# A change to a kernel

A Trainium2 kernel in Tile. Each change is traced through the code before it is run; then its result is given, and at the end why.

## The inputs

From the reference program:

~~~python
D_MODEL = 1024
BATCH = 1
SEQ = 256
DEPTH = 2
D_FF = 2816
EPS = 1e-6
NSA_HEADS = 8
NSA_KV_GROUPS = 2
HEAD_DIM = 64
NSA_WIDTH = NSA_HEADS * HEAD_DIM
KV_WIDTH = NSA_KV_GROUPS * HEAD_DIM
CMP_BLOCK = 32
CMP_STRIDE = 16
CMP_HIDDEN = 128
SLC_BLOCK = 64
RATIO = SLC_BLOCK // CMP_STRIDE
SLC_TOP_N = 16
WINDOW = 512
Q_BLOCK = 128
FORCE_BONUS = 1e4
CONV_WIDTH = 512
CONV_K = 3
IN_SIZES = (NSA_WIDTH, 3 * NSA_HEADS, KV_WIDTH, KV_WIDTH, KV_WIDTH, KV_WIDTH,
            KV_WIDTH, KV_WIDTH, CONV_WIDTH, CONV_WIDTH, CONV_WIDTH)
IN_COLS = sum(IN_SIZES)
IN_SPLITS = tuple(int(s) for s in np.cumsum(IN_SIZES)[:-1])
MIX_OUT = NSA_WIDTH + CONV_WIDTH
RWKV_HEAD = 64
RWKV_HEADS = D_MODEL // RWKV_HEAD
DECAY_LORA = 64
AAA_LORA = 64
GATE_LORA = 128
LNX_EPS = 64e-5
kernel_name = "hybrid_nsa_shortconv_rwkv7_macaron"
~~~

## The kernel

This version passes the check below. Parts that the changes do not touch are left out, as marked.

~~~python
from contextlib import ExitStack, contextmanager
from math import prod
import concourse.bass as bass
import concourse.tile as tile
from concourse import mybir
from concourse.masks import make_identity
F32 = mybir.dt.float32
F32R = mybir.dt.float32r
AF = mybir.ActivationFunctionType
ALU = mybir.AluOpType
AX = mybir.AxisListType.X
PSUM = bass.MemoryType.PSUM
P = 128
D = 1024
S = 256
# ... lines 16 to 22 left out
class Trunk:
# ... lines 24 to 29 left out
    ATT = "ffafaffafaffaaaafffaafffaafaaafaaafaafffaaafafafaffaffafffaafafafaafffaaafaaaafffffaffaafa"
    RE = 1
    VPIN = 5
    HSV = (0, 2, 3, 4, 7)
    HPIN = 1
    PRE = 14
    CA = 6
    CB = 11
    FILL = "vvvz-vvtvvvbvvvhth-vvvvtthvtvtvv-h-vv-h-"
# ... lines 39 to 45 stand in the diff
        pool = lambda name, bufs, **kw: es.enter_context(tc.tile_pool(name=name, bufs=bufs, **kw))
        self.const = pool("const", 1)
        self.nlo = 0
        self.lead = None
        self.raws = pool("raws", 4)
        self.up = pool("up", 18)
        self.bp = pool("bp", 8)
        self.xp = pool("xp", 4)
# ... lines 54 to 58 left out
        self.ident = self.const.tile([P, P], F32, name="ident")
        make_identity(self.nc, self.ident)
# ... lines 61 to 68 left out
    def bank(self):
        return self.ps_mm.tile([P, 512], F32, name="mm")
    def fbank(self):
        return self.ps_fl.tile([P, 512], F32, name="fl")
    def tbank(self):
        return self.ps_tr.tile([P, 512], F32, name="tr")
    def u(self, dt=F32):
        return self.up.tile([P, 1024], dt, name="u")
    def b8(self, dt=F32):
        return self.bp.tile([P, 2048], dt, name="b8")
    def b8k(self, dt=F32):
        return self.b8(dt)[:, :2048].rearrange("p (k s) -> p k s", s=S)
    def xn(self):
        return self.xp.tile([P, 1024], F32, name="xn")
    def sm(self, name, *shape, bufs=1):
        return self.small.tile([P] + list(shape), F32, name=name, bufs=bufs)
# ... lines 85 to 88 left out
    def pe_after(self, ins):
# ... lines 90 to 92 left out
        for i in traced[n:]:
            if i.engine == mybir.EngineType.PE:
                self.tc.add_manual_dep(i, ins.ins.name, mybir.DependencyInfo(
# ... lines 96 to 108 left out
    def paced(self, main, fill):
        for ins in main:
            step = object()
            with self.pe_after(ins) if ins is not None else ExitStack():
                step = next(fill, step)
    def packed(self):
        t = self.small.tile([P, 1296], F32, name="pk")
# ... lines 116 to 132 left out
    def gain_cols(self, name):
        nc = self.nc
        row, col, pt = self.xn()[0:KD, 0:P], self.sm("gcol", KD), self.tbank()
        nc.sync.dma_start(row, self.A[name].rearrange("(k p) -> k p", p=P))
        nc.tensor.transpose(pt[:, :KD], row, self.ident[0:KD, 0:KD])
        nc.vector.tensor_copy(col, pt[:, :KD])
        return col
    def hl_tiles(self):
        return [self.b8(F32R).rearrange("p (k i s) -> p k i s", k=4, i=2) for _ in range(2)]
    def hl(self, t, k, s=slice(0, S)):
        return tuple(t[k // 4][:, k % 4, i, s] for i in range(2))
    def norm_in(self, gname):
        hilo = []
        def start(m, first=False):
# ... lines 147 to 152 left out
            else:
                hi, lo = self.hT_split(self.pre_norm(m, g), hl, m)
                if m == 0:
                    self.held[:2] = hi.ins, lo.ins
                else:
                    self.later = [hi.ins, lo.ins, self.tail_of["pow"]]
# ... lines 159 to 165 left out
    def split(self, src, hi, lo):
        i = self.nc.scalar.activation(hi, src, AF.Copy)
        return i, self.nc.vector.tensor_sub(lo, src, hi.bitcast(F32))
    def split_u(self, src):
# ... lines 170 to 173 left out
        with ExitStack() as es:
            for i in behind:
                es.enter_context(self.tc.issue_after(i))
            return self.split_free(src)
    def split_free(self, src):
        n = src.shape[1]
        hi, lo = (self.u(F32R)[:, :n * src.shape[2]].rearrange("p (a b) -> p a b", a=n) for _ in range(2))
        self.nlo += 1
        if n == 1 and src.shape[2] == 512:
            if self.nlo % 3 == 0:
                self.nc.vector.tensor_copy(hi, src)
                self.nc.gpsimd.tensor_sub(lo, src, hi.bitcast(F32))
            else:
                self.split(src, hi, lo)
            return hi, lo
        pool = self.share and self.nlo % self.share == 0 and self.free < -4
        self.nc.scalar.activation(hi, src, AF.Copy)
        ax = 1 if n > 1 else 2
        m = src.shape[ax] // (2 if pool else 1)
        for i in range(0, src.shape[ax], m):
            c = (slice(None),) * ax + (slice(i, i + m),)
            (self.nc.gpsimd if pool else self.nc.vector).tensor_sub(lo[c], src[c], hi[c].bitcast(F32))
        return hi, lo
    def load_w(self, src, nk, pieces, transfers=1):
        raw = self.raws.tile([P, nk, src.shape[2]], F32, name="raw")
        n = nk // transfers
        for i in range(0, nk, n):
            self.nc.sync.dma_start(raw[:, i:i + n, :], src[:, i:i + n, :])
        n = nk // pieces
        out = []
        for i in range(pieces):
            hi, lo = self.split_u(raw[:, i * n:(i + 1) * n, :])
            out += [(hi[:, k, :], lo[:, k, :]) for k in range(n)]
        return out
    def cols(self, src, spans):
        raw = self.raws.tile([P, KD, sum(w for _, w in spans)], F32, name="raw")
        o = 0
        for c, w in spans:
            self.nc.sync.dma_start(raw[:, :, o:o + w], src[:, :, c:c + w])
            o += w
        return raw
    def split_cols(self, raw, c0, n):
        nk = min(KD, 1024 // n)
        out = []
        for k0 in range(0, KD, nk):
            hi, lo = self.split_u(raw[:, k0:k0 + nk, c0:c0 + n])
            out += [(hi[:, k, :], lo[:, k, :]) for k in range(nk)]
# ... lines 221 to 226 left out
    def rstd(self, ss):
        nc = self.nc
        r, r2 = self.sm("rstd", 1, bufs=8), self.sm("rstd2", 1, bufs=8)
        nc.scalar.activation(r, ss[1], AF.Identity, bias=ss[0])
        self.tail_of["pow"] = nc.gpsimd.tensor_tensor(r2, r, self.nhalf, op=ALU.pow).ins
        return r2
    def sum_in(self, ss, sq, src, scale, eps):
        s = self.sm("ss", 1, bufs=8)
        i = self.nc.scalar.activation(sq, src, AF.Square, scale=scale, accum_out=s)
        if not ss:
            e = self.sm("sse", 1, bufs=8)
            self.nc.vector.tensor_scalar(e, s, eps, None, op0=ALU.add)
            s = e
        ss.append(s)
        return i
    HALF = (slice(0, 512), slice(512, 1024))
    def pre_norm(self, m, g=None):
        nc = self.nc
        xn, xg = self.xn(), self.x[m] if g is None else self.xn()
        ss = []
        for sl in self.HALF:
            self.tail_of["sq"] = self.sum_in(ss, xn[:, sl], self.x[m][:, sl], 1.0 / 32, EPS).ins
            if g is not None:
                nc.vector.tensor_tensor(xg[:, sl], self.x[m][:, sl], g[:, sl], op=ALU.mult)
        r = self.rstd(ss)
        for sl in self.HALF:
            self.tail_of["xn"] = nc.vector.tensor_scalar(xn[:, sl], xg[:, sl], r, None, op0=ALU.mult).ins
        if m == 0 and g is not None:
            self.held, self.free = [self.tail_of[n] for n in ("sq", "xn", "pow")], 4
        return xn
    def transposed(self, src, n):
        pt = self.tbank()
        for j in range(n):
            t = self.nc.tensor.transpose(pt[:, j * P:(j + 1) * P], src[:, j * P:(j + 1) * P], self.ident)
        self.last_tr = t.ins
        return pt[:, :n * P].rearrange("p (a b) -> p a b", b=P)
    def hT_split(self, xn, t, m, g=None):
        for h in range(2):
            pt = self.transposed(xn[:, h * 512:(h + 1) * 512], 4)
            hi, lo = (t[h][:, :, i, m * P:(m + 1) * P] for i in range(2))
            if g is None:
                last = self.split(pt, hi, lo)
                continue
            for i in range(4):
                k = h * 4 + i
                self.nc.scalar.activation(hi[:, i], pt[:, i, :], AF.Copy, scale=g[:, k:k + 1])
                self.nc.vector.scalar_tensor_tensor(lo[:, i], pt[:, i, :], g[:, k:k + 1], hi[:, i].bitcast(F32),
                                                    op0=ALU.mult, op1=ALU.subtract)
        return last if g is None else None
    def post_norm(self, m, g, half):
        nc = self.nc
        c = 0.5 if half else 1.0
        t, sq, ss = self.xn(), self.xn(), []
        def take(b):
            sl = self.HALF[len(ss)]
            self.sum_in(ss, sq[:, sl], b, 1.0 / (32 * c), EPS / (c * c))
            r = self.rstd(ss) if len(ss) == 2 else None
            nc.vector.tensor_mul(t[:, sl], b, g[:, sl])
            if r is not None:
                for sl in self.HALF:
                    nc.vector.scalar_tensor_tensor(self.x[m][:, sl], t[:, sl], r, self.x[m][:, sl],
                                                   op0=ALU.mult, op1=ALU.add)
        return take
    def out_proj(self, w, a, order, split, gname, half, after, by_k=False):
# ... lines 291 to 317 left out
        for i, hh in steps:
# ... lines 319 to 356 left out
    def ffn_body(self, p, ht, after):
# ... lines 358 to 360 left out
        at = []
# ... lines 362 to 367 left out
        for j, src in enumerate((wg, wu)):
# ... lines 369 to 374 left out
        for m in range(2):
# ... lines 376 to 383 left out
            hi, lo = (t[:, 0:4, m * P:(m + 1) * P] for t in at[0])
            self.split(self.transposed(aa, 4), hi, lo)
        for kb in range(4, KF, 2):
# ... lines 387 to 391 left out
            for i in range(2):
                for raw, bank, dst in ((raws[0], self.fbank, sg), (raws[1], self.bank, aa)):
                    b, dst = bank(), dst[:, i * S:(i + 1) * S]
# ... lines 395 to 399 left out
            hi, lo = (t[:, kb % 8:kb % 8 + 2, :] for t in at[kb // 8])
            self.split(aa.rearrange("p (a b) -> p a b", b=S), hi, lo)
        for _ in self.out_proj(lambda k: wd[:, k:k + 2, :], a, list(range(KF)), 14, p + "_post_g", True, after):
# ... lines 403 to 406 left out
    def l0_body(self, ht, after):
        nc, A = self.nc, self.A
        self.share = self.SHQ
        V, T, G, SC = nc.vector, nc.tensor, nc.gpsimd, nc.scalar
        ident = self.ident
        H, NB = 8, 32
        BIG = 1e30
        pk = self.packed()
# ... lines 415 to 445 left out
        for k0 in range(0, KD, 3):
            n = min(3, KD - k0)
            hi, lo = (self.u(F32R)[:, :n * 280].rearrange("p (a b) -> p a b", a=n) for _ in range(2))
# ... lines 449 to 575 left out
        sums = [pk(3, H) for m in range(2)]
        cf = [pk(3, H) for m in range(2)]
        oa = [None, None]
        def combine(m, i, ob):
# ... lines 580 to 584 left out
            dst = oa[m][:, 0 if first else 1]
# ... lines 586 to 588 left out
        def attend(m):
# ... lines 590 to 595 left out
            nm = [self.sm("nm", H, bufs=4) for _ in range(2)]
            def scores(pieces):
                b = self.bank()
                sp = self.xn()
                s, pT = sp[:, :512], sp[:, 512:]
                for i in range(2):
                    br, h = pieces[i if m else 2 * i]
                    rows = slice(h // 4 * 64, h // 4 * 64 + 64)
                    self.mm3(b[:, i * S:(i + 1) * S], [q[rows, h % 4, m * P:(m + 1) * P] for q in qhl],
                             [k[rows, br, :] if m else k[rows, :, :P] for k in khl], True, True)
                for i, (br, h) in enumerate(pieces):
                    V.tensor_tensor_reduce(s[:, i * L:(i + 1) * L], b[:, i * L:(i + 1) * L], bias[0][:, h, S - L:],
                                           1.0, -3.0e38, ALU.add, ALU.max, nm[br][:, h:h + 1])
                h0, h1 = pieces[0][1], pieces[-1][1] + 1
                for br in sorted({br for br, _ in pieces}):
                    V.tensor_scalar(nm[br][:, h0:h1], nm[br][:, h0:h1], -1.0, None, op0=ALU.mult)
                for i, (br, h) in enumerate(pieces):
                    SC.activation(s[:, i * L:(i + 1) * L], s[:, i * L:(i + 1) * L], AF.Exp, bias=nm[br][:, h:h + 1],
                                  accum_out=sums[m][:, 1 + br, h:h + 1])
                return s, pT
            def turn(s, pT):
                SC.activation(pT.rearrange("p (a b) -> p a b", b=P), self.transposed(s, 4), AF.Copy)
            def apply(pieces, pT):
                for i, (br, h) in enumerate(pieces):
                    if br not in o:
                        o[br] = self.bank()
                    g = h // 4
                    for c in range(m + 1):
                        j = i * (m + 1) + c
                        T.matmul(o[br][:, h * 64:(h + 1) * 64], pT[:, j * P:(j + 1) * P],
# ... lines 626 to 639 left out
        def attend_cmp(m):
            sc = self.xn()[:, :H * NB].rearrange("p (h n) -> p h n", h=H)
            b = self.bank()
            for r in range(4):
                T.matmul(b[:, r * 2 * NB:(r + 1) * 2 * NB], qT[:, r, m * P:(m + 1) * P],
# ... lines 645 to 648 left out
            mx = self.sm("cmx", H, bufs=2)
            V.tensor_reduce(mx, sc, axis=AX, op=ALU.max)
            V.tensor_sub(sc, sc, mx[:, :, None].to_broadcast([P, H, NB]))
            SC.activation(sc, sc, AF.Exp)
            V.tensor_mul(sc, sc, cval[:, m:m + 1, :].to_broadcast([P, H, NB]))
            V.tensor_reduce(sums[m][:, 0, :], sc, axis=AX, op=ALU.add)
            V.tensor_scalar(sums[m][:, 0, :], sums[m][:, 0, :], 1e-30, None, op0=ALU.max)
            yield
            pT = self.xn()[:, :256]
            SC.activation(pT.rearrange("p (a b) -> p a b", b=P),
                          self.transposed(sc.rearrange("p h n -> p (h n)"), 2), AF.Copy)
            yield
            b = self.bank()
            for g in range(2):
                T.matmul(b[:, g * 256:(g + 1) * 256], pT[:, g * P:(g + 1) * P], vbd[g].rearrange("p a b -> p (a b)"),
# ... lines 664 to 666 left out
        def finish(m):
            s = (slice(None), slice(0, 4), slice(m * P, (m + 1) * P))
            self.split(self.transposed(oa[m][:, 0].rearrange("p a b -> p (a b)"), 4), mhi[s], mlo[s])
            yield
        def conv():
            for i0 in range(0, 4, 2):
                raws = [self.cols(win, [(1304 + s * 512 + i0 * P, 256)]) for s in (1, 2, 0)]
                for i in range(i0, i0 + 2):
                    cv = self.u()
                    cc, y, z = cv[:, 0:S], cv[:, S:2 * S], cv[:, 512:512 + S + 2]
                    G.memset(z[:, 0:2], 0.0)
                    for j in range(3):
                        w = self.split_cols(raws[j], (i - i0) * P, P)
                        b = self.fbank()[:, :S]
                        yield from gather(b, [(w[k], hh(k)) for k in range(KD)])
                        if j == 0:
                            SC.activation(cc, b, AF.Copy)
                        elif j == 1:
                            V.tensor_mul(z[:, 2:], b, cc)
                            SC.activation(y, z[:, 2:], AF.Identity, scale=ccol[:, i, 2:3], bias=ccol[:, i, 3:4])
                            V.scalar_tensor_tensor(y, z[:, 1:S + 1], ccol[:, i, 1:2], y, op0=ALU.mult, op1=ALU.add)
                            V.scalar_tensor_tensor(y, z[:, 0:S], ccol[:, i, 0:1], y, op0=ALU.mult, op1=ALU.add)
# ... lines 689 to 697 left out
        w1, w2, bias = {}, {}, []
        for _ in seq(queries(0), vals(0)):
# ... lines 700 to 706 left out
        for _ in seq(main, fill, mk):
# ... lines 708 to 714 left out
        for _ in seq(main, fill):
            pass
        for _ in self.out_proj(lambda k: wout[:, k:k + 2, :], a,
# ... lines 718 to 727 left out
    def l1_setup(self, st):
        nc, A = self.nc, self.A
        V, T, G = nc.vector, nc.tensor, nc.gpsimd
        st["g"] = self.gain("l1_mix_pre_g")
        rows = self.xn()
# ... lines 733 to 736 left out
        pk = st["pk"] = self.packed()
        cols = st["cols"] = pk(KD, 16)
        pt = self.tbank()
        for k in range(KD):
            T.transpose(pt[:, k * 12:k * 12 + 11], rows[0:11, k * P:(k + 1) * P], self.ident[0:11, 0:11])
        V.tensor_copy(cols[:, :, 0:11], pt[:, :96].rearrange("p (a b) -> p a b", b=12)[:, :, 0:11])
        V.tensor_scalar(cols[:, :, 12:14], cols[:, :, 6:8], 0.5, None, op0=ALU.mult)
        V.tensor_scalar(cols[:, :, 14:15], cols[:, :, 9:10], 0.5, None, op0=ALU.mult)
        V.tensor_scalar(cols[:, :, 15:16], cols[:, :, 9:10], -0.5, 1.0, op0=ALU.mult, op1=ALU.add)
# ... lines 746 to 749 left out
        for o, i in ((0, 1), (64, 4)):
            G.tensor_tensor(st["mda"][:, :, o:o + 64], st["da"][:, :, o:o + 64],
                            cols[:, :, i:i + 1].to_broadcast([P, KD, 64]), op=ALU.mult)
        st["hT"], st["xx"] = self.b8k(), self.b8k()
        st["xv"] = self.b8k()
    def l1_mixin(self, st, out, i, k, t0, n):
        self.nc.vector.scalar_tensor_tensor(out, st["xx"][:, k, t0:t0 + n], st["cols"][:, k, i:i + 1],
                                            st["hT"][:, k, t0:t0 + n], op0=ALU.mult, op1=ALU.add)
# ... lines 758 to 760 left out
    def l1_start(self, st, m):
        V, SC = self.nc.vector, self.nc.scalar
# ... lines 763 to 767 left out
        xn = self.pre_norm(m, st["g"])
        t0, t1 = max(1, m * P), (m + 1) * P
        for hh in range(2):
            ks = slice(hh * 4, hh * 4 + 4)
            pt = self.transposed(xn[:, hh * 512:(hh + 1) * 512], 4)
            SC.activation(hT[:, ks, m * P:(m + 1) * P], pt, AF.Copy)
            V.tensor_sub(xx[:, ks, t0:t1], hT[:, ks, t0 - 1:t1 - 1], hT[:, ks, t0:t1])
            if m == 0:
                V.tensor_scalar(xx[:, ks, 0:1], hT[:, ks, 0:1], -1.0, None, op0=ALU.mult)
# ... lines 777 to 781 left out
    def l1_body(self, st, after):
        nc, A = self.nc, self.A
        self.share = 3
        pk = st["pk"]
        V, T, G, SC = nc.vector, nc.tensor, nc.gpsimd, nc.scalar
        ident = self.ident
        NC, CH, C = 8, 4, 64
# ... lines 789 to 791 left out
        m4 = lambda t: t.rearrange("p (m s) -> p m s", m=CH)
        lo, hi = slice(0, 64), slice(64, 128)
        half = (lo, hi)
        ones = pk(1)
        V.memset(ones, 1.0)
        mask = pk(P)
        for ps in half:
            V.memset(mask[ps], 1.0)
            for o, op in ((0, ALU.is_gt), (64, ALU.is_ge)):
                G.affine_select(mask[ps, o:o + 64], mask[ps, o:o + 64], [[1, 64]], op, 0.0, 0, -1)
        rst = pk(CH * 65)
        V.memset(rst, 1.0)
        V.memset(rst[:, 0:CH * 65:65], 0.0)
        sel = self.small.tile([P, NC, 16], F32R, name="sel")
        sel1 = self.xn()[:, :NC * 16]
        V.memset(sel1, 0.0)
        for q in range(2):
            V.memset(sel1[half[q], q:q + 127:18], 1.0)
        SC.activation(sel, sel1.rearrange("p (c h) -> p c h", h=16), AF.Copy)
        hid, hg = pk(S), pk(S)
        vmean = pk(2, 16)
        def lora_da(m):
            b = self.bank()[:, :P]
            s = slice(m * P, (m + 1) * P)
            for k in range(KD):
                T.matmul(b, st["da"][:, k, :], hT[:, k, s], start=k == 0, stop=False)
            for k in range(KD):
                T.matmul(b, st["mda"][:, k, :], xx[:, k, s], start=False, stop=k == KD - 1)
            SC.activation(hid[lo, s], b[lo], AF.Tanh)
            SC.activation(hid[hi, s], b[hi], AF.Copy)
        VT, ZV = [], []
        def values(hh, m):
            if len(VT) == hh:
                VT.append(self.gains.tile([P, 2, 512], F32, name="gain"))
            b = self.bank()
            for k in range(KD):
                if k % 4 == 0 and (hh, k // 4) not in st["vraw"]:
                    self.l1_vraw(st, hh, k // 4)
                T.matmul(b, st["xv"][:, k, m * P:(m + 1) * P], st["vraw"][hh, k // 4][:, k % 4, :],
                         start=k == 0, stop=k == KD - 1)
# ... lines 832 to 856 stand in the diff
                for _ in g:
                    pass
# ... lines 859 to 865 stand in the diff
        lora_da(0)
        v = values(0, 0)
        for i in range(KD + 1):
            with self.tc.issue_after(self.last_tr) if i >= self.VPIN and self.last_tr is not None else ExitStack():
                next(v, None)
        lora_da(1)
        g1 = self.u().rearrange("p (k f) -> p k f", k=KD)
        nc.sync.dma_start(g1, self.kview("l1_w_g1"))
# ... lines 874 to 882 left out
        nc.sync.dma_start(lw2[lo, 0, :], A["l1_w_dec2"])
        nc.sync.dma_start(lw2[hi, 0, :], A["l1_w_a2"])
        nc.sync.dma_start(wg2, A["l1_w_g2"])
        def mixed(i):
            for hh in range(2):
                t = self.xn().rearrange("p (a b) -> p a b", b=S)
# ... lines 889 to 891 left out
        def xsplit(i):
            out = []
            for t in mixed(i):
                h_, l_ = self.split_u(t)
                out += [(h_[:, j, :], l_[:, j, :]) for j in range(4)]
            return out
        def sblock(ws, x):
            b = self.bank()
# ... lines 900 to 904 left out
        def mixes():
            for k in range(KD):
                if k % 4 == 0:
                    t = self.xn().rearrange("p (a b) -> p a b", b=S)
                self.l1_mixin(st, t[:, k % 4, :], 2, k, 0, S)
                if k % 4 == 3:
                    h_, l_ = self.split_u(t)
                    xk.extend((h_[:, j, :], l_[:, j, :]) for j in range(4))
# ... lines 913 to 920 left out
        for c in range(NC):
            b = sblock(rw.pop(c), xr)
            SC.activation(KR(c)[:, :, 64:128], m4(b), AF.Copy)
            for n in range(c + 1, min(c + 1 + self.RE, NC)):
# ... lines 925 to 933 left out
        gk = [self.b8()[:, :2048].rearrange("p (c j s) -> p c j s", c=4, j=CH) for _ in range(2)]
        self.share = 0
        ff = pk(NC, CH)
        hs = self.tbank()
        dt = self.gains.tile([P, 1024], F32, name="gain")
        dt4 = dt.rearrange("p (t j h) -> p t j h", j=2, h=16)
        AM = []
        def kstep(c, kw):
            pa, pb = self.xn(), self.xn()
# ... lines 943 to 947 left out
            cs = slice(c * P, (c + 1) * P)
            for ps, dst, o in ((lo, cz4[:, :, 1:], W0), (hi, m4(ta), A0)):
                b = self.fbank()
                T.matmul(b[:, :S], lw2[ps, 0, cs], hid[ps, :], start=True, stop=True)
                SC.activation(dst, m4(b[:, :S]), AF.Tanh, scale=0.5, bias=col(o))
            G.memset(cz4[:, :, 0:1], 0.0)
            G.tensor_scalar(cz4[:, :, 1:], cz4[:, :, 1:], 0.5, 0.5, op0=ALU.mult, op1=ALU.add)
            V.tensor_tensor_scan(cz, rst, cz, 0.0, ALU.mult, ALU.add)
            SC.activation(m4(ep), cz4[:, :, 1:], AF.Exp, scale=KAPPA)
            SC.activation(cz, cz, AF.Exp, scale=-KAPPA)
            G.tensor_scalar(ff[:, c, :], cz4[:, :, 64], 1.0, None, op0=ALU.mult)
            G.tensor_scalar(ku, ta, col(KA), col(KB), op0=ALU.mult, op1=ALU.add)
            V.scalar_tensor_tensor(ta, ta, 1.0, ep, op0=ALU.add, op1=ALU.mult)
            b = sblock(kw, xk)
            SC.activation(kr, b, AF.Copy, scale=col(KK))
            SC.activation(sp[:, :S], b, AF.Square, scale=col(KK))
            V.tensor_mul(ku, b, ku)
            kap, r = KR(c)[:, :, 0:64], KR(c)[:, :, 64:128]
            V.tensor_mul(kap, m4(kr), cz4[:, :, 0:64])
            V.tensor_mul(r, r, cz4[:, :, 1:])
            V.scalar_tensor_tensor(BK(c)[:, :, 0:64], m4(kr), 0.5, m4(ta), op0=ALU.mult, op1=ALU.mult)
            G.tensor_tensor(BK(c)[:, :, 64:128], m4(ku), m4(ep), op=ALU.mult)
            V.scalar_tensor_tensor(m4(sp[:, S:]), r, col(RK), BK(c)[:, :, 64:128], op0=ALU.mult, op1=ALU.mult)
            return sp
        hsp = self.b8(F32R).rearrange("p (a b s) -> p a b s", a=2, b=2)
        def head_sums(c):
            for i in range(2):
                t = T.matmul(hs[0:16, :], sel[:, c, :], hsp[:, c % 2, i], start=c + i == 0, stop=c + i == NC)
            return t.ins
        def head_split(c, sp):
            for o in (0, S):
                h_, l_ = (hsp[:, c % 2, i, o:o + S] for i in range(2))
                SC.activation(h_, sp[:, o:o + S], AF.Copy)
                (V if c in self.HSV else G).tensor_sub(l_, sp[:, o:o + S], h_.bitcast(F32))
        def gram(c):
            t = self.u().rearrange("p (q j s) -> p q j s", q=2, j=CH)
# ... lines 984 to 991 stand in the diff
                for h_ in range(2):
# ... lines 993 to 999 stand in the diff
                        else:
                            V.tensor_copy(dst, src)
        for c in range(NC):
            if c % 2 == 0:
                raw = self.cols(wk, [(c * P, 2 * P)])
            sp = kstep(c, self.split_cols(raw, (c % 2) * P, P))
            if c:
                gram(c - 1)
                head_sums(c - 1)
            head_split(c, sp)
            if c >= 6:
                self.l1_vraw(st, 0, c - 6)
        gram(NC - 1)
        last_hs = head_sums(NC - 1)
# ... lines 1014 to 1020 stand in the diff
        for j in range(2):
            T.transpose(pt[:, j * 16:j * 16 + 16], t16[0:16, j * P:(j + 1) * P], ident[0:16, 0:16])
        V.tensor_scalar(rnc, pt[:, 0:32], 1e-12, None, op0=ALU.max)
        V.reciprocal(rnc, rnc)
# ... lines 1025 to 1031 stand in the diff
            SC.activation(bon, b[:, 0:32].rearrange("p (m h) -> p m h", m=2), AF.Copy)
            yield
        XT, X1 = [], []
        def base():
            li, xi = self.xn(), self.xn()
            SC.activation(xi, ones.to_broadcast([P, 1024]), AF.Copy, scale=0.0)
            V.memset(xi[:, 0:1024:33], 1.0)
            V.transpose(li, dt)
            rni = pk(32)
            V.transpose(rni, rnc)
            l3 = li.rearrange("p (i j) -> p i j", j=32)
            V.tensor_mul(l3, l3, rni[:, :, None].to_broadcast([P, 32, 32]))
            x3 = xi.rearrange("p (i j) -> p i j", j=32)
            tm = self.xn()
            groups = ((V, 0, self.CA, 0), (V, self.CA, self.CB, 320), (G, self.CB, 32, 640))
            for j in range(31):
                n = 31 - j
                act = [(e, c0, min(j + 1, c1) - c0, tm[:, o:]) for e, c0, c1, o in groups if c0 <= j]
                act = [(e, x3[:, j + 1:, c0:c0 + w], x3[:, j:j + 1, c0:c0 + w].to_broadcast([P, n, w]),
                        l3[:, j + 1:, j:j + 1].to_broadcast([P, n, w]),
                        t[:, :n * w].rearrange("p (a b) -> p a b", b=w)) for e, c0, w, t in act]
                for e, _, row, col, t in act:
                    e.tensor_tensor(t, col, row, op=ALU.mult)
                ins = [e.tensor_tensor(x, x, t, op=ALU.subtract) for e, x, _, _, t in act]
                yield ins[0]
            xt, xs = self.u(), self.u()
            V.transpose(xs.rearrange("p (j h) -> p j h", h=32), xi.rearrange("p (i j) -> p j i", j=32))
            V.transpose(xt, xi)
            xc.extend([xs, xt.rearrange("p (t h) -> p h t", h=32)])
# ... lines 1061 to 1093 stand in the diff
            for j in range(CH - 1):
                t = self.u().rearrange("p (c d) -> p c d", c=NC)
                tok.append(t)
# ... lines 1097 to 1103 stand in the diff
        def gate_in():
            b = self.bank()[:, :S]
            for k in range(KD):
                T.matmul(b, g1[:, k, :], xg[:, k, :], start=k == 0, stop=k == KD - 1)
                if k % 2:
                    yield
            SC.activation(hg, b, AF.Tanh, scale=0.5)
            G.tensor_scalar(hg, hg, 0.5, 0.5, op0=ALU.mult, op1=ALU.add)
            yield
        def gates():
            for m in range(2):
                LG[m] = self.u()
                for hh in range(2):
                    b = self.fbank()
                    sl = slice(hh * 512, (hh + 1) * 512)
                    T.matmul(b, hg[:, m * P:(m + 1) * P], wg2[:, sl], start=True, stop=True)
                    if hh:
                        SC.activation(LG[m][:, sl], b, AF.Copy)
# ... lines 1122 to 1124 left out
        def affine(m):
            if not lnx:
                lnx.append(self.raws.tile([P, 2, 1024], F32, name="raw"))
# ... lines 1128 to 1130 left out
            QG[m] = qg
            for hh in range(2):
                sl = slice(hh * 512, (hh + 1) * 512)
                G.tensor_tensor(qg[:, sl].rearrange("p (h d) -> p h d", d=64),
                                VT[hh][:, m, :].rearrange("p (h d) -> p h d", d=64),
                                bon[:, m, hh * 8:hh * 8 + 8, None].to_broadcast([P, 8, 64]), op=ALU.mult)
                G.tensor_tensor(qg[:, sl], qg[:, sl], lnx[0][:, 1, sl], op=ALU.add)
                yield
# ... lines 1139 to 1178 stand in the diff
                    b = self.tbank()[:, :256].rearrange("p (c i) -> p c i", c=4)
                    for c in range(4 * h, 4 * h + 4):
# ... lines 1181 to 1220 stand in the diff
            V.tensor_mul(t, r, r)
            V.scalar_tensor_tensor(t, t, -0.5, v, op0=ALU.mult, op1=ALU.mult)
# ... lines 1223 to 1238 stand in the diff
            for h in range(2):
                sl = slice(h * 512, h * 512 + 512)
                e = G if (m, h) in self.HP else V
                e.tensor_tensor(y[:, sl], y[:, sl], LG[m][:, sl], op=ALU.mult)
                e.tensor_tensor(y[:, sl], y[:, sl], QG[m][:, sl], op=ALU.add)
            yield
            self.hT_split(y, mx, m)
            yield
        def seq(*gens):
            for g in gens:
                yield from g
# ... lines 1250 to 1258 stand in the diff
            for p in self.FILL:
                if p in parts:
                    next(parts[p])
                yield
        fill = fill()
        for i in range(self.PRE):
            with self.tc.issue_after(last_hs) if i >= self.HPIN else ExitStack():
                next(fill)
# ... lines 1267 to 1269 left out
        def late(g, first=0):
            E = mybir.EngineType
            for _ in range(first):
                next(g)
                yield
            for _ in iter(int, 1):
                with self.behind(E.DVE), self.behind(E.Activation), self.behind(E.Pool):
                    if next(g, g) is g:
                        return
# ... lines 1279 to 1285 stand in the diff
        parts |= {str(j): chain(j) for j in range(CH)}
        parts |= {"abcd"[j]: late(chunk_norm(j), 2) for j in range(CH)}
        parts |= dict(x=x64(0), y=x64(1), s=late(spread1()), e=late(parts["v"]), p=late(head_out(0)), q=head_out(1),
                      A=late(affine(0)), B=late(affine(1)), o=late(out))
        with self.pe_in_order():
            for p in self.TAIL:
                if p == "/":
                    self.share = 2
# ... lines 1294 to 1298 left out
def build(tc, A, stages):
    with ExitStack() as es:
# ... lines 1301 to 1310 left out
        for i, (_, body) in enumerate(parts):
# ... lines 1312 to 1330 left out
~~~

## The check

Each version is built for the chip and then run in the instruction-level simulator with its race detector on. The run must end, and the outputs must be finite and agree with the reference within bounds. A version can fail by a data race, a semaphore race, a deadlock, NaN or inf, wrong values, a read of memory that it has not written, or a refusal by the build. The simulator fills memory that was never written with NaN and refuses most reads of bytes that still belong to an earlier tile. Tile gives a tile its slot at its first write; tiles of one tag take their slots in the order in which the code first writes them, while other ready work may be reordered; a deadlock over slots is found when the kernel is built. The race detector takes semaphore waits and drains, with what follows from them, as order. Queue order serves between TensorE's matmuls and transposes, except in the row-tile case below; on another engine it does not order a compute instruction's write after an earlier compute instruction's read, whatever the distance. It also counts as data races, when nothing orders them, two engines on one PSUM bank and 32-partition quadrant, reads included; two matmuls from different row tiles of one tiling mode into one bank and quadrant; and two Pool instructions in which different Q7 cores both read or both write the same 16 partitions, the cores being counted from each operand's start partition. A wait on an engine's compute instruction covers its earlier compute instructions. Most reads of SBUF or PSUM bytes last written under another tensor's name are refused, padding included.

## Change 1, to the kernel above

~~~diff
--- before.py
+++ after.py
@@ -39,7 +39,6 @@
     TAIL = ("vvvgvz0xxvxx0A00gAggsB0eA000aAy1a1y1a1aa1yBy11b1bb2B22b2B2b222ocpocc33cc33p3d/3dooddodqooo"
             "ooooooq")
     WIDE = (1, 3)
-    MA = ()
     HP = ((1, 0),)
     def __init__(self, tc, A, es):
         self.tc, self.nc, self.A = tc, tc.nc, A
@@ -832,25 +831,27 @@
                 yield
             b3, v3 = (t.rearrange("p (h d) -> p h d", d=64) for t in (b, VT[hh][:, m, :]))
             vm = vmean[:, m, hh * 8:hh * 8 + 8]
-            z3 = lambda j: ZV[m][hi, j, hh * 8:hh * 8 + 8, :]
-            bc = lambda j: vm[half[j], :, None].to_broadcast([64, 8, 64])
+            z3 = lambda j, q: ZV[m][half[1 - q], j, hh * 8 + q:hh * 8 + 8:2, :]
+            bc = lambda j, q: vm[half[j], q:8:2, None].to_broadcast([64, 4, 64])
+            jq = [(j, q) for j in range(2) for q in range(2)]
             if hh * m:
                 SC.activation(VT[hh][:, m, :], b, AF.Copy)
                 V.tensor_reduce(vm, b3, axis=AX, op=ALU.add)
                 V.tensor_scalar(vm, vm, -1.0 / 64, None, op0=ALU.mult)
-                for j in range(2):
-                    V.tensor_add(z3(j), v3[half[j]], bc(j))
+                for j, q in jq:
+                    V.tensor_add(z3(j, q), v3[half[j], q:8:2], bc(j, q))
                 yield
                 return
             for h in range(8):
                 SC.activation(v3[:, h], b3[:, h], AF.Copy, accum_out=vm[:, h:h + 1])
             SC.activation(vm, vm, AF.Copy, scale=-1.0 / 64)
-            for j in range(2):
+            for j, q in jq:
                 if hh + m:
-                    for h in range(8):
-                        SC.activation(z3(j)[:, h], v3[half[j], h], AF.Identity, bias=vm[half[j], h:h + 1])
+                    for h in range(4):
+                        i = 2 * h + q
+                        SC.activation(z3(j, q)[:, h], v3[half[j], i], AF.Identity, bias=vm[half[j], i:i + 1])
                 else:
-                    G.tensor_tensor(z3(j), v3[half[j]], bc(j), op=ALU.add)
+                    G.tensor_tensor(z3(j, q), v3[half[j], q:8:2], bc(j, q), op=ALU.add)
             yield
         def run(*gens):
             for g in gens:
@@ -859,7 +860,6 @@
         kr_ = [self.b8()[:, :2048].rearrange("p (c j s) -> p c j s", c=4, j=CH) for _ in range(2)]
         def zv_tile():
             ZV.append(self.b8()[:, :2048].rearrange("p (j h d) -> p j h d", j=2, h=16))
-            G.memset(ZV[-1][lo], 0.0)
         zv_tile()
         BK = lambda c: gk[c // 4][:, c % 4]
         KR = lambda c: kr_[c // 4][:, c % 4]
@@ -984,8 +984,10 @@
             AM.append(t)
             b = [self.bank().rearrange("p (j s) -> p j s", j=CH) for _ in range(2)]
             for j in range(CH):
-                for q in range(2):
-                    T.matmul(b[q][:, j, :], BK(c)[half[q], j, :], KR(c)[half[q], j, :], start=True, stop=True)
+                T.matmul(b[0][:, j, :], BK(c)[lo, j, :], KR(c)[lo, j, :], start=True, stop=True)
+                for s in range(2):
+                    T.matmul(b[1][half[1 - s], j, :], BK(c)[hi, j, s * 64:s * 64 + 64], KR(c)[hi, j, :],
+                             start=True, stop=True)
             for q in range(2):
                 V.tensor_mul(t[:, q], b[q], mask[:, None, :].to_broadcast([P, CH, P]))
             for g in range(2):
@@ -993,7 +995,8 @@
                     s = slice(h_ * 32, h_ * 32 + 32)
                     d = slice(g * 64 + h_ * 32, g * 64 + h_ * 32 + 32)
                     for q in range(2):
-                        src = t[s, q, 2 * g:2 * g + 2, s].rearrange("p j t -> p t j")
+                        r = slice(q * 64 + h_ * 32, q * 64 + h_ * 32 + 32)
+                        src = t[r, q, 2 * g:2 * g + 2, s].rearrange("p j t -> p t j")
                         dst = dt4[d, :, :, 2 * c + q]
                         if q:
                             SC.activation(dst, src, AF.Copy)
@@ -1014,7 +1017,7 @@
         zv_tile()
         t16 = self.xn()[:, :512]
         rnc, bon = pk(32), pk(2, 16)
-        rn = pk(CH, 16)
+        rn = pk(CH, NC)
         V.tensor_copy(t16[0:16, :S].rearrange("p (j g t) -> p g j t", g=2, j=2),
                       hs[0:16, :S].rearrange("p (g j t) -> p g j t", g=2, j=2))
         pt = self.tbank()
@@ -1025,7 +1028,9 @@
         def bonus():
             SC.activation(t16[0:16, S:], hs[0:16, S:], AF.Copy)
             for g in range(2):
-                SC.activation(rn[lo, 2 * g:2 * g + 2, :], rnc[half[g]].rearrange("p (j h) -> p j h", j=2), AF.Copy)
+                for q in range(2):
+                    SC.activation(rn[half[q], 2 * g:2 * g + 2, :],
+                                  rnc[half[g]].rearrange("p (j c q) -> p j c q", j=2, q=2)[:, :, :, q], AF.Copy)
             b = self.bank()
             for m in range(2):
                 T.transpose(b[:, m * 16:m * 16 + 16], t16[0:16, S + m * P:S + (m + 1) * P], ident[0:16, 0:16])
@@ -1061,33 +1066,37 @@
             yield spread(0)
         xc = []
         def spread(g):
-            xs, xt = xc
-            x1 = xs
-            if g:
-                x1 = self.xn()
-                SC.activation(x1[0:32, :], xs[64:96, :], AF.Copy)
-            X1.append(x1[0:32, :].rearrange("p (j h) -> p h j", h=32))
-            SC.activation(XT[g][0:32, :, 0:32], xt[g * 64:g * 64 + 32], AF.Copy)
-            return V.tensor_copy(XT[g][32:64, :, 32:64], xt[g * 64 + 32:g * 64 + 64])
+            xs, xt = (t.rearrange("p (j c q) t -> p j c q t", j=2, q=2)
+                      for t in (xc[0].rearrange("p (t h) -> p h t", h=32), xc[1]))
+            x1 = self.xn().rearrange("p (j c t) -> p j c t", j=2, c=16)[:, :, :NC]
+            far = slice(64 - g * 64, 96 - g * 64)
+            SC.activation(x1[far], xs[g * 64:g * 64 + 32, :, :, 1 - g], AF.Copy)
+            own = xs[g * 64:g * 64 + 32, :, :, g]
+            X1.append((own, x1[far]) if g == 0 else (x1[far], own))
+            for q in range(2):
+                SC.activation(XT[g][q * 64:q * 64 + 32, :, :, 0:32], xt[g * 64:g * 64 + 32, :, :, q], AF.Copy)
+            for q in range(2):
+                ins = V.tensor_copy(XT[g][q * 64 + 32:q * 64 + 64, :, :, 32:64], xt[g * 64 + 32:g * 64 + 64, :, :, q])
+            return ins
         def x64(g):
-            mid = slice(32, 64)
-            tt = self.xn()[mid].rearrange("p (j h s) -> p j h s", j=2, s=32)
+            top = [slice(q * 64, q * 64 + 32) for q in range(2)]
+            mid = [slice(q * 64 + 32, q * 64 + 64) for q in range(2)]
+            tt = self.xn()[:, :512].rearrange("p (j c s) -> p j c s", j=2, s=32)
             for j in range(2):
-                b = self.tbank()[mid].rearrange("p (h s) -> p h s", s=32)
-                for h in range(16):
-                    T.matmul(b[:, h, :], AM[h // 2][0:32, h % 2, 2 * g + j, 32:64], X1[g][:, j * 16 + h, :],
-                             start=True, stop=True)
-                ins = V.tensor_mul(tt[:, j], b, rn[mid, 2 * g + j, :, None].to_broadcast([32, 16, 32]))
+                b = self.tbank()[:, :256].rearrange("p (c s) -> p c s", s=32)
+                for c in range(NC):
+                    for q in range(2):
+                        T.matmul(b[half[q], c, :], AM[c][top[q], q, 2 * g + j, 0:64], X1[g][q][:, j, c, :],
+                                 start=True, stop=True)
+                ins = V.tensor_mul(tt[:, j], b, rn[:, 2 * g + j, :, None].to_broadcast([P, NC, 32]))
                 yield ins
             for j in range(2):
-                b = self.tbank()[0:32].rearrange("p (h s) -> p h s", s=32)
-                for h in range(16):
-                    T.matmul(b[:, h, :], tt[:, j, h, :], XT[g][mid, j * 16 + h, 32:64], start=True, stop=True)
-                dst = XT[g][0:32, j * 16:j * 16 + 16, 32:64]
-                if g:
-                    SC.activation(dst, b, AF.Copy, scale=-1.0)
-                else:
-                    V.tensor_scalar(dst, b, -1.0, None, op0=ALU.mult)
+                b = self.tbank()[:, :256].rearrange("p (c s) -> p c s", s=32)
+                for c in range(NC):
+                    for q in range(2):
+                        T.matmul(b[top[q], c, :], tt[mid[q], j, c, :], XT[g][mid[q], j, c, 32:64], start=True, stop=True)
+                V.tensor_scalar(XT[g][top[0], j, :, 32:64], b[top[0]], -1.0, None, op0=ALU.mult)
+                SC.activation(XT[g][top[1], j, :, 32:64], b[top[1]], AF.Copy, scale=-1.0)
                 yield
         tok = []
         def tokens():
@@ -1097,7 +1106,10 @@
                 for hf in range(2):
                     b = self.tbank().rearrange("p (c d) -> p c d", c=4)
                     for i in range(4):
-                        T.transpose(b[:, i, :], BK(hf * 4 + i)[:, j, :], ident)
+                        bk = BK(hf * 4 + i)[:, j, :]
+                        T.transpose(b[:, i, 0:64], bk[lo], ident[lo, 0:64])
+                        T.transpose(b[lo, i, 64:128], bk[hi, 64:128], ident[hi, 64:128])
+                        T.matmul(b[hi, i, 64:128], bk[hi, 0:64], ident[hi, 64:128], start=True, stop=True)
                     SC.activation(t[:, hf * 4:hf * 4 + 4, :], b, AF.Copy)
                     yield
         LG, QG, lnx = {}, {}, []
@@ -1139,40 +1151,40 @@
                 G.tensor_tensor(qg[:, sl], qg[:, sl], lg[:, sl], op=ALU.mult)
                 G.tensor_tensor(lg[:, sl], lg[:, sl], lnx[0][:, 0, sl], op=ALU.mult)
                 yield
-        state = self.u().rearrange("p (q c i) -> p q c i", q=2, c=NC)
-        for q in range(2):
-            G.memset(state[half[1 - q], q], 0.0)
+        state = self.u()[:, :512].rearrange("p (c i) -> p c i", c=NC)
         YB = {}
         def chain(j):
             m, jj = j // 2, j % 2
             zv = lambda c, q: ZV[m][:, jj, 2 * c + q, :]
             u = self.xn()
-            u4 = u.rearrange("p (c q i) -> p c q i", q=2, i=64)
-            ffb = lambda ps, cs: ff[ps, cs, j:j + 1].to_broadcast([ps.stop - ps.start, cs.stop - cs.start, 64])
-            hd = [slice(8 * h, 8 * h + 8) for h in range(2)]
+            u3 = u[:, :512].rearrange("p (c i) -> p c i", c=NC)
+            ffb = lambda cs: ff[:, cs, j:j + 1].to_broadcast([P, cs.stop - cs.start, 64])
             ch = [slice(4 * h, 4 * h + 4) for h in range(2)]
-            kb = YB[j] = [self.bank().rearrange("p (c q i) -> p c q i", c=4, q=2) for _ in range(2)]
-            if j:
-                for c in range(NC):
-                    T.matmul(kb[c // 4][:, c % 4], KR(c)[:, j, :], state[:, :, c, :], start=c % 4 == 0, stop=False)
+            cq = [[(c, q) for c in range(4 * h, 4 * h + 4) for q in range(2)] for h in range(2)]
+            kb = YB[j] = [self.bank().rearrange("p (x c i) -> p c x i", c=4, x=2) for _ in range(2)]
             for h in range(2):
-                for c in range(4 * h, 4 * h + 4):
-                    for q in range(2):
-                        T.matmul(kb[h][lo, c % 4, q, :], AM[c][:, q, j, 0:64], zv(c, q),
-                                 start=not j and c % 4 + q == 0, stop=c % 4 + q == 4)
-                V.scalar_tensor_tensor(u4[lo, ch[h]], kb[h][lo], -1.0,
-                                       rn[lo, j, hd[h], None].to_broadcast([64, 8, 64]).rearrange("p (c q) i -> p c q i", q=2),
-                                       op0=ALU.mult, op1=ALU.mult)
+                for c, q in cq[h]:
+                    T.matmul(kb[h][half[q], c % 4, 0, :], AM[c][half[1 - q], q, j, 0:64], zv(c, q)[half[1 - q]],
+                             start=c % 4 == 0, stop=False)
+            for h in range(2):
+                for c, q in cq[h] if j else ():
+                    T.matmul(kb[h][half[q], c % 4, 0, :], KR(c)[half[q], j, 0:64], state[half[q], c, :],
+                             start=False, stop=False)
+                V.scalar_tensor_tensor(u3[:, ch[h]], kb[h][:, :, 0, :], -1.0,
+                                       rn[:, j, ch[h], None].to_broadcast([P, 4, 64]), op0=ALU.mult, op1=ALU.mult)
                 yield
             if 0 < j < CH - 1:
                 sf = self.xn()[:, :512].rearrange("p (c i) -> p c i", c=NC)
-                for q in range(2):
-                    G.tensor_tensor(sf[half[q]], state[half[q], q], ffb(half[q], slice(0, NC)), op=ALU.mult)
+                G.tensor_tensor(sf, state, ffb(slice(0, NC)), op=ALU.mult)
             for h in range(2):
-                b = (self.fbank() if j < 2 else self.tbank())[lo].rearrange("p (c i) -> p c i", c=8)
-                for n in range(8 * h, 8 * h + 8):
-                    T.matmul(b[:, n % 8, :], XT[m][lo, jj * 16 + n, :], u4[lo, n // 2, n % 2, :], start=True, stop=True)
-                SC.activation(ZV[m][lo, jj, hd[h], :], b, AF.Copy)
+                b = (self.fbank() if j < 2 else self.tbank())[:, :256].rearrange("p (c i) -> p c i", c=4)
+                for c, q in cq[h]:
+                    T.matmul(b[half[q], c % 4, :], XT[m][half[q], jj, c, :], u3[half[q], c, :], start=True, stop=True)
+                SC.activation(ZV[m][lo, jj, 8 * h:8 * h + 8:2, :], b[lo], AF.Copy)
+                SC.activation(ZV[m][hi, jj, 8 * h + 1:8 * h + 8:2, :], b[hi], AF.Copy)
+                for c, q in cq[h] if j else ():
+                    T.matmul(kb[h][half[1 - q], c % 4, 1, :], KR(c)[half[q], j, 64:128], state[half[q], c, :],
+                             start=False, stop=False)
                 yield
             if j < CH - 1:
                 for h in range(2):
@@ -1181,40 +1193,36 @@
                         for q in range(2):
                             T.matmul(b[half[q], c % 4, :], tok[j][:, c, q * 64:q * 64 + 64], zv(c, q), start=True, stop=True)
                     if j:
-                        t = u[:, h * 512:h * 512 + 256].rearrange("p (c i) -> p c i", c=4)
-                        V.tensor_mul(t, b, ffb(slice(0, P), ch[h]))
-                    for q in range(2):
-                        ps = half[q]
-                        dst = state[ps, q, ch[h]]
-                        if j:
-                            V.tensor_add(dst, sf[ps, ch[h]], t[ps])
-                        else:
-                            V.tensor_mul(dst, b[ps], ffb(ps, ch[h]))
+                        t = u[:, 512 + h * 256:768 + h * 256].rearrange("p (c i) -> p c i", c=4)
+                        V.tensor_mul(t, b, ffb(ch[h]))
+                        V.tensor_add(state[:, ch[h]], sf[:, ch[h]], t)
+                    else:
+                        V.tensor_mul(state[:, ch[h]], b, ffb(ch[h]))
                     yield
             for h in range(2):
-                for c in range(4 * h, 4 * h + 4):
-                    for q in range(2):
-                        T.matmul(kb[h][hi, c % 4, q, :], AM[c][:, q, j, 64:128], zv(c, q),
-                                 start=not j and c % 4 + q == 0, stop=c % 4 + q == 4)
+                for c, q in cq[h]:
+                    T.matmul(kb[h][half[1 - q], c % 4, 1, :], AM[c][:, q, j, 64:128], zv(c, q),
+                             start=False, stop=c % 4 == 3)
                 yield
         mx, ys = [], {}
+        sq = self.b8()
         def chunk_norm(j):
             m, jj = j // 2, j % 2
             if m not in ys:
                 ys[m] = self.xn()
-            var, rs = self.sm("var", 16, bufs=2), self.sm("rs", 16, bufs=2)
+            v, r = self.sm("var", NC, bufs=2), self.sm("rs", NC, bufs=2)
             for h in range(2):
                 if j in self.WIDE:
-                    y2 = ys[m][hi, h * 512:h * 512 + 512]
-                    SC.activation(y2.rearrange("p (c q i) -> p c q i", c=4, q=2), YB[j][h][hi], AF.Square, scale=0.125)
-                    V.tensor_reduce(var[hi, h * 8:h * 8 + 8], y2.rearrange("p (n i) -> p n i", i=64), axis=AX, op=ALU.add)
+                    y2 = sq[:, h * 256:h * 256 + 256].rearrange("p (c i) -> p c i", c=4)
+                    SC.activation(y2, YB[j][h][:, :, 1, :], AF.Square, scale=0.125)
+                    V.tensor_reduce(v[:, h * 4:h * 4 + 4], y2, axis=AX, op=ALU.add)
                     yield
                     continue
-                for n in range(8):
-                    SC.activation(ys[m][hi, n * 64:n * 64 + 64], YB[j][h][hi, n // 2, n % 2, :], AF.Square, scale=0.125,
-                                  accum_out=var[hi, h * 8 + n:h * 8 + n + 1])
-                yield
-            v, r, t = var[hi], rs[hi], self.sm("root", 16, bufs=2)[hi]
+                for c in range(4):
+                    SC.activation(sq[:, 512 + c * 64:576 + c * 64], YB[j][h][:, c, 1, :], AF.Square, scale=0.125,
+                                  accum_out=v[:, h * 4 + c:h * 4 + c + 1])
+                yield
+            t = self.sm("root", NC, bufs=2)
             V.tensor_scalar(v, v, 64e-5, None, op0=ALU.add)
             SC.activation(t, v, AF.Sqrt)
             V.reciprocal(r, t)
@@ -1223,16 +1231,10 @@
             V.scalar_tensor_tensor(r, t, 1.5, r, op0=ALU.add, op1=ALU.mult)
             yield
             for h in range(2):
-                hd = slice(8 * h, 8 * h + 8)
-                if (j, h) in self.MA:
-                    for n in range(8):
-                        SC.activation(ys[m][half[jj], h * 512 + n * 64:h * 512 + n * 64 + 64], YB[j][h][hi, n // 2, n % 2, :],
-                                      AF.Copy, scale=rs[hi, h * 8 + n:h * 8 + n + 1])
-                    yield
-                    continue
-                V.tensor_mul(ys[m][half[jj], h * 512:h * 512 + 512].rearrange("p (n i) -> p n i", i=64),
-                             YB[j][h][hi].rearrange("p c q i -> p (c q) i"),
-                             rs[hi, hd, None].to_broadcast([64, 8, 64]))
+                y4 = ys[m][half[jj], h * 512:h * 512 + 512].rearrange("p (c q i) -> p c q i", c=4, q=2)
+                for q in range(2):
+                    V.tensor_mul(y4[:, :, q, :], YB[j][h][half[1 - q], :, 1, :],
+                                 r[half[1 - q], h * 4:h * 4 + 4, None].to_broadcast([64, 4, 64]))
                 yield
         def head_out(m):
             y = ys[m]
@@ -1250,9 +1252,12 @@
         def a(k, m):
             return self.hl(mx, k, slice(m * P, (m + 1) * P))
         def zeros():
-            for _ in range(2):
-                XT.append(self.b8()[:, :2048].rearrange("p (h t) -> p h t", t=64))
-                SC.activation(XT[-1][32:64, :, 0:32], ones[32:64, :, None].to_broadcast([32, 32, 32]), AF.Copy, scale=0.0)
+            t = self.b8()
+            for g in range(2):
+                XT.append(t[:, g * 1024:g * 1024 + 1024].rearrange("p (j c t) -> p j c t", j=2, c=NC))
+                for r in (slice(32, 64), slice(96, 128)):
+                    SC.activation(XT[g].rearrange("p j c t -> p (j c) t")[r, :, 0:32],
+                                  ones[r, :, None].to_broadcast([32, 16, 32]), AF.Copy, scale=0.0)
                 yield
         parts = dict(b=bonus(), t=tokens(), v=seq(values(0, 1), values(1, 0), values(1, 1)), h=gate_in(), z=zeros(), g=gates())
         def fill():
@@ -1279,7 +1284,7 @@
                 yield
         def spread1():
             spread(1)
-            SC.activation(self.sm("root", 16, bufs=2)[:, 0:1], ones, AF.Sqrt)
+            SC.activation(self.sm("root", NC, bufs=2)[:, 0:1], ones, AF.Sqrt)
             yield
         mx.extend(self.hl_tiles())
         out = self.out_proj(lambda k: wo[:, k:k + 2, :], a, list(range(KD)), 0, "l1_mix_post_g", False, after, True)
~~~

### Trace

1. Hunks in order.
a. `MA` is removed.
b. `values`: `ZV` is written by head parity q into `half[1 - q]`.
c. `zv_tile`: `G.memset(ZV[-1][lo], 0.0)` is removed.
d. `gram`: the `b[1]` matmul becomes two, with output halves swapped; `src` rows move to `r`.
e. `rn` becomes `[CH, NC]`; `bonus` fills both halves.
f. `spread`, `x64`, `zeros`: `XT` becomes one `b8` tile, odd heads on partitions 64-127; new matmuls from row tiles 0/64 and 32/96 into `tbank`; a V and an SC read of one bank.
g. `tokens`: one transpose becomes two transposes and a matmul into one `tbank`.
h. `chain`: `state` shrinks to 512 columns, its memsets go; `kb` becomes `p c x i`; matmuls use 64-row operands.
i. `chunk_norm`: new `sq = self.b8()`; `var`, `rs`, `root` shrink to NC.

2. The rule for TensorE writes. The Trainium skill, page "PSUM — Partial Sum Buffer", states that different row tiles may not write one bank at once, that software must order them, and that two such writes into one bank and quadrant raise a collision. The check counts this pair as a race when both are of one tiling mode, and queue order does not serve. The skill page "TensorE: Matmul & The Clock Gate" takes the row tile from the operands' start partition and the column tile from the output's start partition. The new matmuls of `gram`, `tokens`, `x64` and those into `kb` are therefore listed as (rows, output partitions, bank).

3. `gram`, j=0. `b[0]`: rows 0-63, output 0-127. `b[1]`, s=0: rows 64-127, output 64-127; s=1: rows 64-127, output 0-63. Each bank sees one row tile. All 128 partitions and 512 columns of both banks are written before `V.tensor_mul(t[:, q], b[q], mask...)`. For q=1 the B rows (s=0) sit on `hi`, and `r = slice(q * 64 + h_ * 32, ...)` reads 64-95 and 96-127, which matches. `mask` is built identically for both halves. No conflict.

4. `tokens`, i=0, one bank `b` of 4 × 128 columns:
- `T.transpose(b[:, i, 0:64], bk[lo], ident[lo, 0:64])`: operands on 0-63, `bk[lo]` is [64, 128], output partitions 0-127.
- `T.transpose(b[lo, i, 64:128], bk[hi, 64:128], ...)`: operands on 64-127, output 0-63.
- `T.matmul(b[hi, i, 64:128], bk[hi, 0:64], ...)`: operands on 64-127, output 64-127.
Do different row tiles meet in a quadrant? Yes: row tile 0 writes quadrants 0-3 and row tile 64 writes the same four, back to back with no wait. The first has shape 64×128 and the other two 64×64, so the tiling modes differ if mode follows shape, and the counted case is one mode. The Trainium skill does not say how these shapes map to modes. This is a possible race, left open. Coverage is full: columns 0-63 and 64-127 on all partitions before the SC copy.

5. `x64`, first loop: q=0 rows 0-31, output 0-63; q=1 rows 64-95, output 64-127. The quadrants are disjoint. `X1[0] = (own, x1[far])` starts at 0 and 64; `X1[1] = (x1[far], own)` has `far = slice(0, 32)` and `own` at 64, so both match `top[q]`. Second loop: rows 32-63 to output 0-31, rows 96-127 to output 64-95, disjoint again. V reads `b[top[0]]` (quadrant 0), SC reads `b[top[1]]` (quadrant 2): no shared quadrant. `rn` is written on both halves by `bonus` for j=0..3.

6. `XT` coverage per q: top rows columns 0-31 (`spread`, SC), mid rows 32-63 (`spread`, V), mid rows 0-31 (`zeros`), top rows 32-63 (`x64`). All 64×64 entries have a writer.

7. `ZV` without the memset. `values` writes head parity q on `half[1 - q]`. `chain` writes even heads on `lo` and odd heads on `hi`, which is `half[q]`. The first read is `zv(c, q)[half[1 - q]]`, the values half only. Full `zv(c, q)` is read after both SC copies, at h=0 heads 0-7 and h=1 heads 8-15. `state` is first written at j=0 by `V.tensor_mul(state[:, ch[h]], ...)` and read only `if j`. No unwritten read arises.

8. `chain`, bank `kb[h]`, trip j=0. First loop: q=0 has operands on `half[1]` (row tile 64), output `half[0]`; q=1 has row tile 0, output `half[1]`. Both are 64×64 and the quadrants are disjoint within this loop. With j=0 the state loops are empty. The last loop uses `AM[c][:, q, j, 64:128]`, 128 rows from partition 0, which depends on `ZV`, written through SC, PE and the V read of `kb`. It is ordered after the first loop.

9. Trip j=1 (also 2 and 3). The first loop issues 16 matmuls, c=0..7. Then, for h=0, c=0, q=0:
`T.matmul(kb[h][half[q], c % 4, 0, :], KR(c)[half[q], j, 0:64], state[half[q], c, :], start=False, ...)`.
Operands start at partition 0, shape 64×64, output partitions 0-63, columns 0-63 of `kb[0]`. The first loop wrote the very same elements from `AM[c][half[1 - q], ...]`, row tile 64, also 64×64. So row tiles 64 and 0 of one tiling mode write one bank, quadrants 0-1; for q=1, row tiles 0 and 64 write quadrants 2-3. Does anything order them? The later matmul's inputs are `KR` and `state`; `state` comes from chain j-1's V writes, which follow chain j-1's matmuls, issued before these under `self.pe_in_order()`. A wait on those writes covers nothing of chain j's first loop. No `yield` and no reader of `kb` lies between the two loops; the V read follows the second. For h=1 the pair is closer still. On the printed lines only queue order joins them, and the check does not accept it across row tiles. This is a data race at j=1, 2 and 3.

10. Later writes to `kb`: `kb[h][half[1 - q], c % 4, 1, :]` from row tile `half[q]` is a write after V's read of that bank, so it waits on V, which waited on the earlier matmuls. The final 128-row matmuls wait on the SC copies into `ZV`; for h=1 those copies follow only the `XT` matmuls, but the shape differs from 64×64.

11. Accumulation flags. `start=c % 4 == 0` fires once per half, at c=0 or 4, clearing only that half's quadrants; the two groups lie in different quadrants. The x=1 columns find clear bits and overwrite, then accumulate at j>0. The sums are consistent.

12. Space. `XT` drops from two `b8` tiles to one and `sq` adds one, so the count is unchanged. `sq` columns 0-511 and 512-767 are written before any read. `spread` takes one more `xn` tile at g=0 from a pool of 4; the lines that fix the interleaving are left out, so the live count cannot be formed. `stop=c % 4 == 3` is set for both q, once per half.

13. Weighing. No build refusal or slot deadlock follows from the printed lines. The `tokens` pair in step 4 runs earlier but depends on the mode; the pair in step 9 is one mode, the same elements and different row tiles on every schedule. Both are PSUM conflicts between TensorE writes. The forecast is a data race, at the latest in `chain(1)` on `kb[0]`.

Verdict before the run: it fails with a data race (chance of passing: 17 in 100).

### Result

The version failed with a data race.

~~~text
PsumBankConflict: PSUM bank conflict (core 0): PE WRITE(tr_7529) and the earlier PE WRITE(tr_7529) both use PSUM bank 7, partitions 0-31, and nothing orders them: the earlier instruction is PE instruction #4298 and engine PE is only synchronized with PE instructions through #4290. PSUM collision: two Tensor Engine matmuls from different row tiles (stationary operands at SBUF partitions 0 and 64, tiling mode 64x128) write the same PSUM bank quadrant (partitions 0-127 and 0-63) without ordering. The PE array runs different row tiles of one tiling mode concurrently; on trn2 this is NRT error 1004 (PSUM_COLLISION) at 4 or more fp32 columns per matmul and silently wrong sums at 1-2 columns.
Prior Instruction I-7530 :  PE Matmult wait:S[Activation_49]>=711 out=[dt.float32@tr_7529_set:[[512, 128], [1, 64]]] in=[dt.float32@ident_85_set:[[128, 64], [1, 64]], dt.float32@b8_6820_set:[[2048, 64], [1, 128]]] start_tensor_calc=True stop_tensor_calc=True is_transpose=True tile_size=(64, 128) tile_position=(0, 0) 
Current Instruction I-7531 :  PE Matmult out=[dt.float32@tr_7529_set+64:[[512, 64], [1, 64]]] in=[dt.float32@ident_85_set+8256:[[128, 64], [1, 64]], dt.float32@b8_6820_set+131136:[[2048, 64], [1, 64]]] start_tensor_calc=True stop_tensor_calc=True is_transpose=True tile_size=(64, 64) tile_position=(64, 0) 
~~~

## Trying a fix

Step 4 holds: I-7530 and I-7531 are the two transposes of `tokens` on tr_7529, bank 7, row tiles 0 and 64. A repair must give them one row tile; 128-row operands do. Step 9's pair on `kb[h]` is the same slip and needs a wait.

~~~diff
--- before.py
+++ after.py
@@ -1108,7 +1108,7 @@
                     for i in range(4):
                         bk = BK(hf * 4 + i)[:, j, :]
-                        T.transpose(b[:, i, 0:64], bk[lo], ident[lo, 0:64])
-                        T.transpose(b[lo, i, 64:128], bk[hi, 64:128], ident[hi, 64:128])
-                        T.matmul(b[hi, i, 64:128], bk[hi, 0:64], ident[hi, 64:128], start=True, stop=True)
+                        T.matmul(b[:, i, 0:64], bk, ident[:, 0:64], start=True, stop=True)
+                        T.matmul(b[lo, i, 64:128], bk[:, 64:128], ident[:, 64:128], start=True, stop=True)
+                        T.matmul(b[hi, i, 64:128], bk[:, 0:64], ident[:, 64:128], start=True, stop=True)
                     SC.activation(t[:, hf * 4:hf * 4 + 4, :], b, AF.Copy)
                     yield
@@ -1167,4 +1167,6 @@
                     T.matmul(kb[h][half[q], c % 4, 0, :], AM[c][half[1 - q], q, j, 0:64], zv(c, q)[half[1 - q]],
                              start=c % 4 == 0, stop=False)
+                if j:
+                    V.tensor_copy(u3[:, ch[h], 0:1], kb[h][:, :, 0, 0:1])
             for h in range(2):
                 for c, q in cq[h] if j else ():
~~~

All `tokens` products now use 128 rows from partition 0, and zero columns of `ident` drop the unwanted half. In `chain`, V's copy waits for the first loop and the state matmuls wait for V, so the row tiles are ordered; the copied column is overwritten later. No slot is added. The main risk is a fault that the first stop hid, such as another row-tile pair or the interleaving in left-out lines; the two known pairs are closed. Chance of passing: 69 in 100.

The patched version stopped with an error in the simulator.

~~~text
RuntimeError: Attempt to read from psum tensor mm_7889 but that data is in the middle of an accumulation group. 
~~~

### A second try, on top of the first

The `tokens` race is no longer reported, so that part of the first cause held; the run now stops on a refusal it had hidden. A read of mm_7889, likely a `kb` bank, meets an open accumulation group. In `chain` the first loop starts at `c % 4 == 0` with `stop=False`, the state loop has `stop=False` too, and V's `scalar_tensor_tensor` reads columns x=0 after them, already at j=0. The added `tensor_copy` at j=1 reads an equally open group, so that patch fell short. The kernel before the change set `stop` before this read. A repair can close each group before its reader and keep the row tiles ordered. Three groups do so: the values product, the state product that V adds, and x=1, started afresh once x=0 has been read.

~~~diff
--- before.py
+++ after.py
@@ -1166,12 +1166,14 @@
                 for c, q in cq[h]:
                     T.matmul(kb[h][half[q], c % 4, 0, :], AM[c][half[1 - q], q, j, 0:64], zv(c, q)[half[1 - q]],
-                             start=c % 4 == 0, stop=False)
+                             start=c % 4 == 0, stop=c % 4 == 3)
                 if j:
-                    V.tensor_copy(u3[:, ch[h], 0:1], kb[h][:, :, 0, 0:1])
+                    V.tensor_copy(u3[:, ch[h]], kb[h][:, :, 0, :])
             for h in range(2):
                 for c, q in cq[h] if j else ():
                     T.matmul(kb[h][half[q], c % 4, 0, :], KR(c)[half[q], j, 0:64], state[half[q], c, :],
-                             start=False, stop=False)
-                V.scalar_tensor_tensor(u3[:, ch[h]], kb[h][:, :, 0, :], -1.0,
+                             start=c % 4 == 0, stop=c % 4 == 3)
+                if j:
+                    V.tensor_add(u3[:, ch[h]], kb[h][:, :, 0, :], u3[:, ch[h]])
+                V.scalar_tensor_tensor(u3[:, ch[h]], u3[:, ch[h]] if j else kb[h][:, :, 0, :], -1.0,
                                        rn[:, j, ch[h], None].to_broadcast([P, 4, 64]), op0=ALU.mult, op1=ALU.mult)
                 yield
@@ -1187,5 +1189,5 @@
                 for c, q in cq[h] if j else ():
                     T.matmul(kb[h][half[1 - q], c % 4, 1, :], KR(c)[half[q], j, 64:128], state[half[q], c, :],
-                             start=False, stop=False)
+                             start=c % 4 == 0, stop=False)
                 yield
             if j < CH - 1:
@@ -1205,5 +1207,5 @@
                 for c, q in cq[h]:
                     T.matmul(kb[h][half[1 - q], c % 4, 1, :], AM[c][:, q, j, 64:128], zv(c, q),
-                             start=False, stop=c % 4 == 3)
+                             start=not j and c % 4 == 0, stop=c % 4 == 3)
                 yield
         mx, ys = [], {}
~~~

Each V read of x=0 now follows a `stop` in both halves, and x=1 opens its own group once per half and closes it before `chunk_norm` reads. V's copy waits for the values products and the state products wait for that copy, so the opposite row tiles stay ordered. x=0 is dead when x=1 starts. The sum only changes its rounding. The remaining risk is a later fault not yet reached, chiefly between 64-row and 128-row matmuls. Chance of passing: 75 in 100.

The patched version passed the check.

The runs confirm that the `tokens` race and the open-group refusal are gone; the patched version was not run on a chip. It cures them: one row tile in `tokens`, and in `chain` a `stop` before each read of x=0. V's copy also puts a real wait between the two row tiles of the `kb` pair, which no run had reported; that wait's hunk was not tested alone. The refusal names only mm_7889; that it was a `kb` bank is borne out by the second patch, which changes lines of `chain` alone. It gives up the single accumulation group for x=0, for two more V instructions per half at j>0. In the first cause, "A repair must give them one row tile" is false: a wait or separate banks would also serve. The first try's "zero columns of `ident`" is also false: no column of `ident` is all zero. In `ident[:, 0:64]` rows 64-127 are zero, and in `ident[:, 64:128]` rows 0-63 are, and these zero rows drop the unwanted half of `bk`.

## Why change 1 failed

The rule: different row tiles of one tiling mode writing one bank and quadrant need a wait or an explicit drain between them, even at disjoint columns; queue order does not serve. The collision is in the Trainium skill, page "PSUM — Partial Sum Buffer". Only the first message shows that these two float32 transposes, with `tile_size` (64, 128) and (64, 64), count as one mode. Before the change, `tokens` used one 128-row transpose from partition 0, and the `kb` matmuls had 128-row operands from partition 0.

The second fault is a read of an open accumulation group, which the simulator refuses. The older `chain` set `stop` at `c % 4 + q == 4` before V read `lo`; the change left `stop=False` in both loops ahead of V's read of x=0, at every j.

On a chip the two differ. That page and the message give error 1004 from 4 fp32 columns, and the `tokens` writes have 64. The same page allows a synchronised read of a partial sum inside a group and gives `last_mm` no observable effect, so the second is a demand of the check.

The trace in hindsight. The forecast rested on a different pair: step 13 took step 9's `kb` conflict as certain, and the run stopped earlier, in `tokens`. No run tested the `kb` pair as the change wrote it, since both tries put a copy by V between its loops. Step 4 listed the reported transposes correctly but left them open on a guess, "the tiling modes differ if mode follows shape". The message settles it against the guess.

Step 9 is false in "For h=1 the pair is closer still": 8 matmuls lie between the first loop's last write to a bank and the second loop's first, for `kb[0]` and `kb[1]` alike, and h=1 also has a `yield` between. Its claim that the `state` wait covers nothing rested partly on left-out ordering lines.

Steps 11 and 12 followed `start`, and `stop` in the last loop, but did not ask whether a group was closed when V read x=0. Step 13's "No build refusal or slot deadlock" left out a refusal by the simulator, which the first try met.

To carry over. When TensorE transposes or matmuls have operands in different row tiles, such as at partitions 0 and 64, list bank and output quadrants for each and look for a wait or an explicit drain between those of different row tiles that share a quadrant of one bank. A different output width (64×128 against 64×64) did not exempt the pair here. When accumulation is regrouped, the simulator asks that a `stop` has closed the group in its quadrants before each read; check this for each reader.
